# A change to a kernel

A Trainium2 kernel in raw Bass. Each change is traced through the code before it is run; then its result is given, and at the end why.

## The inputs

From the reference program:

~~~python
D_MODEL = 1024
BATCH = 1
SEQ = 2048
DEPTH = 2
DEC_BATCH = 8
DEC_SEQ = 1
PAST_LEN = 4096
PAGE_SIZE = 128
HEAD_DIM = 64
GROUP_W = D_MODEL // 4
CONV_W = GROUP_W
CONV_K = 3
RWKV_W = GROUP_W
RWKV_HEADS = RWKV_W // HEAD_DIM
LORA_W = 64
LORA_A = 64
RWKV_SHIFT_W = 3 * RWKV_W + LORA_W + LORA_A
MLA_HEADS = GROUP_W // HEAD_DIM
Q_RANK = 256
KV_RANK = 128
NOPE_DIM = 64
ROPE_DIM = 32
V_DIM = HEAD_DIM
MLA_W = MLA_HEADS * V_DIM
N_MEM = 256
MEM_HEADS = 4
MEM_W = MEM_HEADS * HEAD_DIM
D_MIX = CONV_W + RWKV_W + MLA_W + MEM_W
IN_SPLITS = (CONV_W, CONV_W, CONV_W, CONV_W, RWKV_SHIFT_W, RWKV_W, Q_RANK, KV_RANK, ROPE_DIM, MLA_W, MEM_W, MEM_W)
D_IN = 4 * CONV_W + RWKV_SHIFT_W + RWKV_W + Q_RANK + KV_RANK + ROPE_DIM + MLA_W + 2 * MEM_W
RWKV_SPLITS = (RWKV_W, RWKV_W, RWKV_W, LORA_W, LORA_A)
Q_BLOCK = 128
RMS_EPS = 1e-6
LNX_EPS = 64e-5
ROPE_BASE = 10000.0
DECAY_SCALE = 0.6065306597
MLA_SCALE = (NOPE_DIM + ROPE_DIM) ** -0.5
NEG_INF = -1e30
~~~

The reference program's inputs, by name, type and shape:

~~~text
x_prompt: float32 [1, 2048, 1024]
x_sample: float32 [8, 1, 1024]
cache_ckv: float32 [2, 320, 128, 128]
cache_krope: float32 [2, 320, 128, 32]
cache_mem_k: float32 [2, 8, 256, 4, 64]
cache_mem_v: float32 [2, 8, 256, 4, 64]
state_conv: float32 [2, 8, 2, 256]
state_rwkv_shift: float32 [2, 8, 896]
state_rwkv: float32 [2, 8, 4, 64, 64]
page_table: int32 [8, 32]
mem_prompt: float32 [1, 256, 1024]
pre_norm_g: float32 [2, 1024]
post_norm_g: float32 [2, 1024]
w_in: float32 [2, 1024, 3360]
w_out: float32 [2, 1024, 1024]
conv_w: float32 [2, 3, 256]
rwkv_mu: float32 [2, 896]
rwkv_w0: float32 [2, 256]
rwkv_w2: float32 [2, 64, 256]
rwkv_a0: float32 [2, 256]
rwkv_a2: float32 [2, 64, 256]
rwkv_k_k: float32 [2, 256]
rwkv_k_a: float32 [2, 256]
rwkv_r_k: float32 [2, 4, 64]
rwkv_lnx_g: float32 [2, 256]
rwkv_lnx_b: float32 [2, 256]
mla_q_norm_g: float32 [2, 256]
mla_w_uq: float32 [2, 256, 384]
mla_kv_norm_g: float32 [2, 128]
mla_w_uk: float32 [2, 128, 4, 64]
mla_w_uv: float32 [2, 128, 4, 64]
mem_norm_g: float32 [2, 1024]
w_mem_k: float32 [2, 1024, 256]
w_mem_v: float32 [2, 1024, 256]
~~~

## The kernel

This version passes the check below. Parts that the changes do not touch are left out, as marked.

~~~python
from contextlib import ExitStack
import concourse.bass as bass
import numpy as np
from concourse import mybir
F32 = mybir.dt.float32
BF16 = mybir.dt.bfloat16
I32 = mybir.dt.int32
ALU = mybir.AluOpType
ACT = mybir.ActivationFunctionType
AX = mybir.AxisListType.X
MULT, ADD, SUB, POW, MAX, MIN = ALU.mult, ALU.add, ALU.subtract, ALU.pow, ALU.max, ALU.min
P = 128
# ... lines 13 to 15 left out
S = 2048
NS = 8
T = 256
NB = S // T
IT = NB + 1
C = 64
HD = 64
NH = 4
# ... lines 24 to 26 left out
NM = 256
KC = 512
DECAY = 0.6065306597
EPS, LN_EPS = 1e-6, 64e-5
MLA_SCALE = (NOPE + RD) ** -0.5
MEM_SCALE = HD ** -0.5
NEG = -1e30
STEPS = sum((b // 2 + 1) * 8 for b in range(NB))
GROUPS = [("wlal", 1792, 128), ("k", 1280, 256), ("r", 1024, 256), ("v", 1536, 256), ("ckv", 2432, 192),
          ("qd", 2176, 256), ("mq", 2848, 256), ("cx", 512, 256), ("cc", 256, 256), ("cb", 0, 256),
          ("cg", 768, 256), ("rg", 1920, 256), ("ag", 2592, 256), ("mg", 3104, 256)]
NG = len(GROUPS)
TILES = [(g, i, 128 * i, min(128, w - 128 * i)) for g, (_, _, w) in enumerate(GROUPS) for i in range((w + 127) // 128)]
NTILES = len(TILES)
BY_ACT = {"wlal", "k", "r", "v", "ckv", "qd", "mq", "cx"}
ACT_TILES = [t for t, x in enumerate(TILES) if GROUPS[x[0]][0] in BY_ACT]
LAST = [max(t for t, x in enumerate(TILES) if x[0] == g) for g in range(NG)]
# ... lines 44 to 83 left out
def rope_tables():
    half = RD // 2
    inv = np.power(np.float32(10000.0), (-np.arange(half, dtype=np.float32) / np.float32(half)))
# ... lines 87 to 91 left out
    def __init__(self, l, block, m=None, e=None):
        self.m, self.e = m, e
        self.l, self.block, self.prompt = l, block, block is not None
        self.px = l * IT + block + 1 if self.prompt else l * IT
        self.ot = l * IT + (block if self.prompt else NB)
# ... lines 97 to 102 left out
        self.steps = 0
        self.turns = self.prompt and block + 1 < NB
class Sig:
    def __init__(self, ctx, nc, name, n, base=0):
        self.h, self.n, self.base = ctx.enter_context(nc.semaphore(name)), n, base
    def at(self, it, k):
        return it * self.n + (k + self.base)
def build_program(nc, a):
    ctx = ExitStack()
    with ctx:
# ... lines 113 to 126 left out
        mix = sb("mix", [P, 8, T])
# ... lines 128 to 132 left out
        mq = sb("mq", [P, 2, T])
# ... lines 134 to 136 left out
        memKT = sb("memKT", [P, 2, NM])
# ... lines 138 to 152 left out
        Ls = sb("Ls", [P, 2, T]); eP = sb("eP", [P, 2, T]); Bp = sb("Bp", [P, 2, T]); Kt = sb("Kt", [P, 2, T])
# ... lines 154 to 158 left out
        XX = sb("XX", [P, NH, 2, P])
# ... lines 160 to 175 left out
        PP = [ctx.enter_context(nc.psum_tensor(f"bank{i}", [P, 512], F32)) for i in range(8)]
# ... lines 177 to 186 left out
        Pm = [Sm[:, :, :].rearrange("p a (b t) -> p (a b) t", b=2), OO[:, :, :].rearrange("p (q b) t -> p q (b t)", b=2)]
        PTm = [PT, XX[:, :, :, :].rearrange("p h a t -> p (h a t)").rearrange("p (q i t) -> p q i t", q=2, i=4)]
        mst = [[st[:, 16 + 4 * i:20 + 4 * i] for i in range(4)], [ml[:, i, 0:4] for i in range(4)]]
# ... lines 190 to 194 left out
        OT = XX[:, :, :, :].rearrange("p h a t -> p h (a t)")
# ... lines 196 to 228 left out
        ident, bones, ones = K("ident"), K("bones"), K("ones")
# ... lines 230 to 260 left out
        s_pj = sig("projected", NTILES, base=1)
        s_pa = sig("projection_read", NTILES)
# ... lines 263 to 311 left out
        s_lv = sig("variance_summed", 1)
# ... lines 313 to 316 left out
        s_ar = sig("probs_transposed_read", STEPS)
# ... lines 318 to 323 left out
        s_uvr = sig("attention_gated", 1)
        s_ms = sig("mem_scores_done", 2)
        s_mx = sig("mem_max_ready", 2)
        s_me = sig("mem_exp_done", 2)
        s_mn = sig("mem_probs_ready", 2)
# ... lines 329 to 331 left out
        s_mix = sig("mixed_ready", 1)
# ... lines 333 to 339 left out
        s_rw = sig("square_root_wanted", 2)
# ... lines 341 to 373 left out
        def prompt_loop(eng, body, l):
            for m in range(NB // 2):
                for e in range(2):
                    body(Block(l, m * 2 + e, m, e), m, e)
        def chunk_width(B, kc, s):
# ... lines 379 to 384 stand in the diff
            return steps_before(B.l, B.m, B.e) + (B.m + 1) * 8
        @blk.sync
        def _(sp):
# ... lines 388 to 392 left out
            for l in range(L):
# ... lines 394 to 398 left out
                sp.wait_ge(s_pj.h, s_pj.at(l * NB, 0))
# ... lines 400 to 443 left out
                def block(B):
                    rope_rows(B)
                    for g in range(2 if B.block else 0, NG):
# ... lines 447 to 451 left out
                        if g == 6 and B.turns:
                            sp.wait_ge(s_od.h, s_od.at(B.ot, 0))
# ... lines 454 to 460 left out
                def store_rows(ot, tok):
                    sp.wait_ge(s_of.h, s_of.at(ot, 1))
                    o = xres[l + 1:l + 2, bass.ds(tok, T), :].rearrange("a (t p) d -> p (a t) d", p=P)
                    sp.dma_start(o, xin[:, :, :]).then_inc(s_od.h, 16)
                def memory_rows(u, it):
                    sp.wait_ge(s_lvr.h, s_lvr.at(it, 1))
                    b = u % NS
                    sp.dma_start(dmk[:, :, :], a["cache_mem_k"][sl, b].rearrange("a (t p) h d -> p (a t) (h d)", p=P)).then_inc(s_dml.h, 16)
# ... lines 469 to 475 stand in the diff
                        sp.dma_start(win[:, g % 2, k0:k1, 0:w], src[:, k0:k1, :]).then_inc(s_wi[g % 2].h, 16)
                def out_weights(it, i):
                    sp.wait_ge(s_wou.h, s_wou.at(it, max(i - 1, 0)))
                    k = OUT_ORDER[i]
                    sp.dma_start(wout[:, i % 2, :], a["w_out"][sl, k * P:(k + 1) * P, :].rearrange("a p n -> (a p) n")).then_inc(s_wo[i % 2].h, 16)
                def prompt_block(B, m, e):
# ... lines 482 to 490 stand in the diff
                        sp.wait_ge(s_od.h, s_od.at(B.ot, 0))
                    src = xres[sl, bass.ds(B.tok, T), :].rearrange("a (t p) d -> p (a t) d", p=P)
                    sp.dma_start(xin[:, :, :], src).then_inc(s_xl.h, 16)
                    for i in range(5, KD):
                        out_weights(B.ot, i)
                    if B.block == 0:
                        B = Block(l, None)
                        rope_rows(B)
                        sp.wait_ge(s_mo.h, s_mo.at(l * NB, 1))
# ... lines 500 to 513 left out
                sp.wait_ge(s_wou.h, s_wou.at(B.ot, 0))
                last_weights(0)
                last_weights(1)
                sp.wait_ge(s_od.h, s_od.at(B.ot, 0))
# ... lines 518 to 524 left out
        def _(pe):
            def mm(out, lhsT, rhs, start=True, stop=True):
                return pe.matmul(out, lhsT, rhs, start=start, stop=stop, skip_group_check=True)
            def tr(out, in_, w):
                return pe.transpose(out, in_, ident[0:w, 0:w])
            def transpose_rows(sig_in, sig_out, it, tiles, w, k):
                for j in range(tiles):
                    pe.wait_ge(sig_in.h, sig_in.at(it, j + 1))
                    for dt in range(KD):
                        c = (dt % 2) * T + j * P
                        last = tr(PP[dt // 2][:, c:c + w], xn[0:w, dt * P:(dt + 1) * P], w)
                    last.then_inc(sig_out.h, k)
            def turn_x(px, j, k=1, bank=6):
                if j and bank == 6:
                    pe.wait_ge(s_hT.h, s_hT.at(px, j))
                pe.wait_ge(s_xn.h, s_xn.at(px, j + k))
                for dt in range(KD):
                    last = tr(PP[bank + dt // 4][:, (dt % 4) * P:(dt % 4 + 1) * P], xn[:, dt * P:(dt + 1) * P], P)
                last.then_inc(s_xt.h, k)
            def halves(bank, n, parts=P):
# ... lines 545 to 551 stand in the diff
                    if f == 64:
                        pe.wait_ge(s_kc.h, s_kc.at(B.ip, 1))
                    if 4 <= t < 15:
                        pe.wait_ge(s_pa.h, s_pa.at(B.ip, t - 3))
                    elif t == 15:
                        pe.wait_ge(s_rw.h, s_rw.at(B.it, 1))
                    elif t == 19:
# ... lines 559 to 564 stand in the diff
                    last = mm(PP[bank][0:f, 0:T + B.ns], win[:, g % 2, k, c:c + f], hT[:, k, 0:T + B.ns], k == 0, k == KD - 1)
                if k1 == KD:
                    last.then_inc(s_pj.h, 1)
# ... lines 568 to 578 left out
            def rest(B, n):
                for s in range(B.steps, B.steps + n):
                    if s < 16:
                        tile(B, 17 + s // 8, s % 8, s % 8 + 1)
                    elif s < 24:
                        h, t = (s - 16) // 2, s % 2
                        if s % 4 == 0:
                            pe.wait_ge(s_qn.h, s_qn.at(B.it, 1))
                            pe.wait_ge(s_pa.h, s_pa.at(B.ip, 18 + h // 2))
                        q = mm(PP[6 + h // 2][:, (h % 2) * T:(h % 2 + 1) * T], wuq[:, t, h, :], qd[:, t, :], t == 0, t == 1)
                        if s % 4 == 3:
                            q.then_inc(s_qp.h, 1)
                    elif s < 28:
                        h = s - 24
                        if h == 0:
                            pe.wait_ge(s_qpr.h, s_qpr.at(B.it, 1))
                        q = mm(PP[6][64 * (h % 2):64 * (h % 2) + 64, (h // 2) * T:(h // 2 + 1) * T], wukn[:, h * NOPE:(h + 1) * NOPE], ckr[:, :])
                        if h == 3:
                            q.then_inc(s_ql.h, 1)
                    elif s < 32:
                        j = (s - 28) // 2
                        if s == 28:
                            pe.wait_ge(s_qpr.h, s_qpr.at(B.it, 2))
                            pe.wait_ge(s_krr.h, s_krr.at(B.it, 1))
                        if s % 2 == 0:
                            tr(PP[7][:, j * P:(j + 1) * P], ckr[:, j * P:(j + 1) * P], P)
                        else:
                            q = tr(PP[7][:, T + j * RD:T + (j + 1) * RD], krr[:, j * P:(j + 1) * P], RD)
                        if s == 31:
                            q.then_inc(s_kr.h, 1)
                    else:
                        tile(B, 19 + (s - 32) // 8, s % 8, s % 8 + 1)
                B.steps += n
# ... lines 612 to 619 left out
            def lora(B):
                pe.wait_ge(s_of.h, s_of.at(B.ot if B.prompt else B.l * IT + 1, 0))
# ... lines 622 to 627 left out
            def key_norms(B):
                pe.wait_ge(s_sq.h, s_sq.at(B.it, 1))
                mm(halves(6, B.n), bones, T2[:, :, 0:B.n]).then_inc(s_sqd.h, 1)
# ... lines 631 to 635 left out
            def bonus(B):
                pe.wait_ge(s_sq.h, s_sq.at(B.it, 3))
                mm(halves(3 if B.prompt else 6, B.n), bones, T2[:, :, 0:B.n]).then_inc(s_sqd.h, 1)
# ... lines 639 to 663 left out
            def rwkv_chunks(B):
                ip = B.ip
                pe.wait_ge(s_pa.h, s_pa.at(ip, 15))
# ... lines 667 to 729 left out
                rest(B, 4)
                pe.wait_ge(s_bor.h, s_bor.at(B.it, 1))
                grams(1)
                rest(B, 4)
                natural(1)
                rest(B, 12)
                for lev in range(5):
                    first_product(lev, 0)
# ... lines 738 to 747 stand in the diff
                        if n == 0:
                            pe.wait_ge(s_xxr.h, s_xxr.at(ip, 9))
# ... lines 750 to 778 left out
                        for p in range(2):
                            for h in range(2):
                                o = PP[4 + c][half(h), p * 64:(p + 1) * 64]
                                mm(o, nats[j][half(c), p, 0, half(h)], gram[j][half(c), 2 * p + h, 2, :], False, False)
# ... lines 783 to 789 stand in the diff
                    kc, s = kc + s // 8, s % 8
                    h, j, w = s % NH, s // NH, chunk_width(B, kc, s)
                    mm(PP[score_bank(s)][:, 0:w], Q96[:, h, j * P:(j + 1) * P],
                       keysT[:, h, kc * KC:kc * KC + w]).then_inc(s_as.h, 1)
                def turn(kc, s):
                    kc, s = kc + s // 8, s % 8
                    pe.wait_ge(s_ae.h, n0 + (kc * 8 + (s + 1)))
                    if kc * 8 + s >= 2:
                        pe.wait_ge(s_ar.h, n0 + (kc * 8 + (s - 1)))
# ... lines 799 to 801 left out
                def values(kc, s):
                    pe.wait_ge(s_ar.h, n0 + (kc * 8 + (s + 1)))
# ... lines 804 to 809 left out
                def step(kc, ahead):
                    for s in range(8):
                        if s + 1 < 8 or ahead:
                            turn(kc, s + 1)
                        if s + 4 < 8 or ahead:
                            scores(kc, s + 4)
                        values(kc, s)
# ... lines 817 to 823 stand in the diff
                for kc in range(m + 1):
# ... lines 825 to 872 stand in the diff
                values(1).then_inc(s_mo.h, 1)
            def group_norm(B, part):
                if part == 0:
                    if B.prompt:
                        pe.wait_ge(s_yr.h, s_yr.at(B.ip, 4))
                    else:
                        pe.wait_ge(s_sy.h, s_sy.at(B.l, 1))
                    if B.prompt:
                        pe.wait_ge(s_ar.h, steps_done(B))
# ... lines 882 to 893 stand in the diff
                    if B.prompt:
                        pe.wait_ge(s_wo[i0 % 2].h, s_wo[i0 % 2].at(B.ip, 16 * (i0 // 2 + 1)))
                    elif i0 == 0:
                        pe.wait_ge(s_wos.h, s_wos.at(B.l, s_wos.n))
                    wo = wout[:, i0 % 2, :] if B.prompt else woutd[i0]
# ... lines 899 to 928 left out
            def decode(n, slot):
# ... lines 930 to 951 left out
                def scores(half):
                    pe.wait_ge(s_dtr.h, s_dtr.at(n, 10 if half else 5))
                    out = [PP[7][32 * j:32 * j + 32, half * P:(half + 1) * P] for j in range(4)]
                    for c in range(4):
                        for j in range(4):
                            mm(out[j], QLz[:, 32 * c:32 * c + 32], kTs[j][:, c * P:(c + 1) * P], c == 0, False)
                    for j in range(4):
                        last = mm(out[j], QRz[:, b, :], krT[half][:, j * P:(j + 1) * P], False, True)
                    last.then_inc(s_ds.h, 1)
# ... lines 961 to 999 left out
                elif slot == 8:
                    pe.wait_ge(s_dm1.h, s_dm1.at(n, 1))
                    tr(PP[7][0:8, 384:512], sd[:, 0:8], P).then_inc(s_dmt.h, 1)
# ... lines 1003 to 1065 left out
        def _(v):
            def drain():
                v.drain()
            def scalars(ap, n):
                return ap.unsqueeze(2).broadcast_to([ap.shape[0], ap.shape[1], n])
# ... lines 1071 to 1081 left out
            def halves(bank, n, parts=P):
                return PP[bank][0:parts, :].rearrange("p (a t) -> p a t", a=2)[:, :, 0:n]
# ... lines 1084 to 1088 left out
            def seen_tiles(B, k):
                if B.prompt:
                    v.wait_ge(s_pa.h, s_pa.at(B.ip, k))
# ... lines 1092 to 1112 left out
            def rwkv_prepare(B):
# ... lines 1114 to 1140 left out
                else:
                    v.tensor_copy(Ls[:, :, 0:n], s_).then_inc(s_sg.h, 1)
# ... lines 1143 to 1152 left out
                v.tensor_scalar(sqn[:, 1, 0:n], PP[7][:, T:T + n], 1.0 / 256, EPS, MULT, ADD).then_inc(s_rw.h, 1)
# ... lines 1154 to 1189 left out
            def bonus(B):
                n = B.n
                v.wait_ge(s_sqd.h, s_sqd.at(B.it, 3))
                v.tensor_tensor(bon[:, :, 0:n], halves(3 if B.prompt else 6, n), pr[:, 4:6, 1:1 + n], MULT).then_inc(s_bor.h, 1)
# ... lines 1194 to 1232 left out
            def convolution(B, part):
                if part < 2:
                    convolve(T, [[u[:, p, 0:T], u[:, p, 1:1 + T]] for p in range(2)], (part,))
                    return
                v.tensor_copy(u[:, :, 0:2], u[:, :, T:T + 2])
                seen_tiles(B, 19)
                v.tensor_tensor(mix[:, 0:2, :], mix[:, 0:2, :], T3[:, :, :], MULT)
                v.wait_ge(s_ge.h, s_ge.at(B.ip, 1))
                v.scalar_tensor_tensor(sw[:, :, :], sw[:, :, :], 1.0, aa[:, :, :], ADD, MULT)
                drain()
                v.scalar_tensor_tensor(mix[:, 0:2, :], mix[:, 0:2, :], 0.5, sw[:, :, :], MULT, MULT)
            def gate(B, i, g):
                x = mix[:, 2 + 2 * i:4 + 2 * i, :]
                v.wait_ge(s_ge.h, s_ge.at(B.ip, i + 2))
                v.scalar_tensor_tensor(x, g[:, :, :], 1.0, x, ADD, MULT)
# ... lines 1248 to 1270 left out
            def rwkv_chunks(B):
# ... lines 1272 to 1299 left out
                for lev in range(5):
# ... lines 1301 to 1303 left out
                    if lev < 2:
# ... lines 1305 to 1312 stand in the diff
                        d = PP[4 + j][:, :].rearrange("p (h k t) -> p k h t", h=NH, k=2)[:, 0:k, :, :]
                        v.tensor_tensor(XI[j][:, 0:k, :, :], XI[j][:, 0:k, :, :], d, SUB).then_inc(s_xxr.h, 1)
                    drain()
                for j in range(2):
                    for c in range(2):
                        Q = slice(64 * c, 64 * c + 64)
                        n = j * 2 + c
                        t = j * P + c * 64 + 63
                        v.tensor_tensor(Sd[:, :, :], BD[:, :, :], eP[:, :, t:t + 1].broadcast_to([P, 2, HD]), MULT)
                        v.wait_ge(s_x0.h, s_x0.at(ip, n + 1))
                        for h in range(2):
# ... lines 1324 to 1330 stand in the diff
                        drain()
                        v.wait_ge(s_su.h, s_su.at(ip, n + 1))
                        for p in range(2):
                            last = v.scalar_tensor_tensor(BD[:, p, :], PP[2][:, p * HD:(p + 1) * HD], eP[:, p, t:t + 1], Sd[:, p, :], MULT, ADD)
                        last.then_inc(s_sur.h, 1)
                        drain()
            def centre(B):
# ... lines 1338 to 1340 left out
                v.scalar_tensor_tensor(y, halves(2, n), -1.0 / HD, y, MULT, ADD)
                drain()
                v.tensor_tensor(T2[:, :, 0:n], y, y, MULT).then_inc(s_lc.h, 1)
# ... lines 1344 to 1350 stand in the diff
                v.wait_ge(s_rd.h, s_rd.at(B.it, 2))
                v.reciprocal(t, t)
# ... lines 1353 to 1365 left out
            def attention(B, l, m, e):
                n0 = steps_before(l, m, e)
                def masked_max(kc, s):
                    kc, u = kc + s // 8, s % 8
                    w, bank = chunk_width(B, kc, u), PP[score_bank(u)]
# ... lines 1371 to 1382 left out
                def accumulate(kc, s):
                    v.wait_ge(s_av.h, n0 + (kc * 8 + (s + 1) + s_av.base))
                    if kc == 0:
                        v.tensor_copy(OO[:, s, :], PP[4 + s % 2][:, 0:R]).then_inc(s_ao.h, 1)
# ... lines 1387 to 1406 left out
                v.reciprocal(ml[:, 2, :], ml[:, 1, :])
                drain()
                v.tensor_tensor(OO[:, :, :], OO[:, :, :], scalars(ml[:, 2, :], P), MULT).then_inc(s_on.h, 1)
            def gate_attention(B):
                n = B.n
                v.wait_ge(s_uv.h, s_uv.at(B.ot, 1))
                for p in range(2):
# ... lines 1414 to 1435 stand in the diff
                v.wait_ge(s_os.h, s_os.at(it, 1))
# ... lines 1437 to 1528 left out
            def decode_max(n):
# ... lines 1530 to 1534 left out
                v.tensor_tensor(sd[:, 0:4], sd[:, 0:4], sns[:, b, :], MAX).then_inc(s_dm1.h, 1)
# ... lines 1536 to 1560 left out
            def sample_memory(l):
# ... lines 1562 to 1571 left out
                v.tensor_copy(st[:, 47:48], st[:, 46:47]).then_inc(s_mix.h, 1)
# ... lines 1573 to 1581 left out
            for l in range(L):
# ... lines 1583 to 1616 left out
                    sample_gates(B, 3, 6)
                    drain()
# ... lines 1619 to 1633 stand in the diff
                        B = Block(l, None)
                        sample_begin(B)
# ... lines 1636 to 1652 left out
                v.tensor_copy(fst[0:HD, 3 * P:5 * P], PP[1][0:HD, 0:2 * P]).then_inc(s_fpr.h, 1)
# ... lines 1654 to 1664 left out
        def _(act):
# ... lines 1666 to 1672 left out
            for l in range(L):
# ... lines 1674 to 1679 left out
                def memory_out():
                    act.wait_ge(s_mem["kvr"].h, s_mem["kvr"].at(l, 1))
                    for j in range(2):
                        act.dma_start(a["mem_k"][sl, j * P:(j + 1) * P, :].rearrange("a m c -> (a m) c"), T1[:, j, :]).then_inc(s_mem["out"].h, 16)
                        act.dma_start(a["mem_v"][sl, j * P:(j + 1) * P, :].rearrange("a m c -> (a m) c"), memV[:, j, :]).then_inc(s_mem["out"].h, 16)
# ... lines 1685 to 1696 left out
                def take_h(px, j, cols, k=1, bank=6):
                    act.wait_ge(s_xt.h, s_xt.at(px, j + k))
                    w = cols.stop - cols.start
                    for dt in range(KD):
                        last = act.mul(hT[:, dt, cols], PP[bank + dt // 4][:, (dt % 4) * P:(dt % 4) * P + w], V("pre", dt))
                    last.then_inc(s_hT.h, k)
                def tile_cols(j):
# ... lines 1704 to 1710 stand in the diff
                    if f == 64:
                        act.activation(krp[:, :], PP[bank][RD:2 * RD, 0:T], ACT.Copy)
                    act.activation(o, PP[bank][0:o.shape[0], 0:T], ACT.Copy).then_inc(s_pa.h, 1)
                def begin(B):
                    it, n, w = B.it, B.n, min(B.n, P)
                    dst = {"wlal": pr[:, 6:7], "k": pr[:, 2:4], "r": pr[:, 0:2], "v": pr[:, 4:6], "qd": qd,
                           "mq": mq if B.prompt else smq, "cx": cxs}
                    def take(name):
                        for t, (g, i, c, f) in enumerate(TILES):
# ... lines 1720 to 1731 left out
                            else:
                                if f == 64:
                                    act.activation(krp[:, 0:n], sproj[RD:2 * RD, t, :], ACT.Copy)
                                act.activation(o, sproj[0:o.shape[0], t, :], ACT.Copy).then_inc(s_pas.h, 1)
                    def halves(bank, m, parts=P):
                        return PP[bank][0:parts, :].rearrange("p (a t) -> p a t", a=2)[:, :, 0:m]
# ... lines 1738 to 1764 left out
                    act.wait_ge(s_rw.h, s_rw.at(it, 1))
# ... lines 1766 to 1782 left out
                    act.activation(kro[0:n, 0, :], PP[6][0:n, 0:RD], ACT.Copy).then_inc(s_coe.h, 1)
# ... lines 1784 to 1786 left out
                def decode(n, t):
                    def keys(g, order):
                        act.wait_ge(s_dt.h, s_dt.at(n, order))
                        act.activation(kTs[g % 4], PP[4 + g % 2][:, :], ACT.Copy).then_inc(s_dtr.h, 1)
                    def rotary(half, order):
                        act.wait_ge(s_dt.h, s_dt.at(n, order))
                        act.activation(krT[half], PP[6][:, :], ACT.Copy).then_inc(s_dtr.h, 1)
# ... lines 1794 to 1799 left out
                    elif t == 3:
                        rotary(0, 5)
                        act.wait_ge(s_qb.h, s_qb.at(n, 1))
                        act.activation(flat3(SA), PP[7][:, 0:256], ACT.Copy).then_inc(s_qbr.h, 1)
# ... lines 1804 to 1810 left out
                    elif t == 6:
                        act.wait_ge(s_ds.h, s_ds.at(n, 2))
                        act.activation(dS, PP[7][:, 0:2 * P], ACT.Copy).then_inc(s_dsr.h, 1)
                    elif t == 9:
# ... lines 1815 to 1821 left out
                        act.activation(sd[:, 56:64], sd[:, 40:48], ACT.Exp, scale=MEM_SCALE).then_inc(s_dxe.h, 1)
# ... lines 1823 to 1838 left out
                def variance_root(B):
                    act.wait_ge(s_rw.h, s_rw.at(B.it, 2))
                    act.activation(T1[:, :, 0:B.n], T1[:, :, 0:B.n], ACT.Sqrt).then_inc(s_rd.h, 1)
                def block(B, m, e):
# ... lines 1843 to 1846 left out
                    def natural(j):
                        act.wait_ge(s_nt.h, s_nt.at(ip, j + 1))
                        for p in range(2):
                            act.activation(nats[j][:, p, :, :], PP[4 + p][:, 0:3 * P].rearrange("p (a t) -> p a t", t=P), ACT.Copy).then_inc(s_ntr.h, 1)
                    def queries(i):
# ... lines 1852 to 1856 left out
                        act.activation(Q96[NOPE:NOPE + RD, H, :], x[NOPE + RD:P], ACT.Copy).then_inc(s_qpr.h, 1)
                    def level(lev):
                        for j in range(2):
                            act.wait_ge(s_q.h, s_q.at(ip, lev * 2 + j + 1))
                            if lev:
                                act.wait_ge(s_xx.h, s_xx.at(ip, (lev - 1) * 2 + j + 1))
                            act.activation(Qs[j], PP[2 * j][:, 0:T].rearrange("p (a t) -> p a t", t=64), ACT.Copy).then_inc(s_qrd.h, 1)
                    def rwkv_out(n):
                        act.wait_ge(s_y.h, s_y.at(ip, n + 1))
                        if n == 0:
                            act.wait_ge(s_cv.h, s_cv.at(ip, 1))
                        act.activation(yy[:, :, n * 64:(n + 1) * 64], PP[4 + n % 2][:, 0:P].rearrange("p (a t) -> p a t", a=2), ACT.Copy).then_inc(s_yr.h, 1)
                    def gate(x, g):
                        act.drain()
                        act.activation(g[:, :, :], x, ACT.Tanh, scale=0.5).then_inc(s_ge.h, 1)
                    natural(0)
                    take_tile(B, 17, mix[:, 0, :])
                    natural(1)
                    take_tile(B, 18, mix[:, 1, :])
                    if B.block == 1:
                        act.wait_ge(s_sts.h, s_sts.at(l, s_sts.n))
# ... lines 1878 to 1889 stand in the diff
                    act.activation(kro[:, :, :], PP[7][:, T:T + 2 * RD].rearrange("p (a t) -> p a t", a=2), ACT.Copy).then_inc(s_krt.h, 1)
                    act.wait_ge(s_krt.h, s_krt.at(ip, 1))
# ... lines 1892 to 1919 stand in the diff
                        w = chunk_width(B, kc, u)
                        act.wait_ge(s_an.h, n0 + (kc * 8 + (u + 1)))
                        act.activation(Sm[:, u % 2, 0:w], PP[score_bank(u)][:, 0:w], ACT.Exp, bias=ml[:, 3, u:u + 1],
                                       scale=MLA_SCALE, accum_out=ml[:, 5, u:u + 1])
                        act.activation(ml[:, 4, u:u + 1], ml[:, 0, u:u + 1], ACT.Exp, bias=ml[:, 3, u:u + 1], scale=-1.0).then_inc(s_ae.h, 1)
                    def take(kc, s):
# ... lines 1926 to 1928 left out
                        act.activation(PT[:, s % 2, 0:k, :], PP[2 + s % 2][:, 0:k * P].rearrange("p (a t) -> p a t", a=k), ACT.Copy).then_inc(s_ar.h, 1)
# ... lines 1930 to 1935 left out
                    for kc in range(m):
                        step(kc, True)
# ... lines 1938 to 1956 stand in the diff
                        normalise(B.px + 1, 1)
                        take_h(B.px + 1, 1, tile_cols(1), bank=2)
# ... lines 1959 to 1995 left out
                for h in range(NH):
                    c = 3 * P + h * HD
                    act.dma_start(a["st_p"][sl, h].rearrange("a i j -> (a i) j"), fst[0:HD, c:c + 64]).then_inc(s_state.h, 16)
# ... lines 1999 to 2002 left out
        def _(pool):
# ... lines 2004 to 2096 left out
~~~

## The check

Each version is built for the chip and then run in the instruction-level simulator with its race detector on. The run must end, and the outputs must be finite and agree with the reference within bounds. A version can fail by a data race, a semaphore race, a deadlock, NaN or inf, wrong values, a read of memory that it has not written, or a refusal by the build. The simulator fills memory that was never written with NaN and refuses most reads of bytes that still belong to an earlier tile.

## Change 1, to the kernel above

~~~diff
--- before.py
+++ after.py
@@ -379,6 +379,8 @@
             return min(KC, (2 * B.block + s // NH + 1) * P - kc * KC)
         def score_bank(s):
             return (0, 1, 6, 7)[s % 4]
+        def tile_bank(t):
+            return t % 4 if t < 15 else 6 + (t - 15) % 2 if t < 25 else 3
         def steps_before(l, m, e):
             return l * STEPS + (m + e) * (m + 1) * 8
         def steps_done(B):
@@ -469,7 +471,10 @@
                     sp.dma_start(dmv[:, :, :], a["cache_mem_v"][sl, b].rearrange("a (t p) h d -> p (a t) (h d)", p=P)).then_inc(s_dml.h, 16)
                 def in_weights(ip, g):
                     _, c0, w = GROUPS[g]
-                    sp.wait_ge(s_pj.h, s_pj.at(ip, 0 if g < 2 else LAST[g - 2] + 1))
+                    if g < 2:
+                        sp.wait_ge(s_pj.h, s_pj.at(ip - 1, LAST[NG - 2 + g] + 1) if ip % NB else s_pj.at(ip, 0))
+                    else:
+                        sp.wait_ge(s_pj.h, s_pj.at(ip, LAST[g - 2] + 1))
                     w = 160 if GROUPS[g][0] == "ckv" else w
                     src = a["w_in"][sl, :, c0:c0 + w].rearrange("a (k p) n -> p (a k) n", p=P)
                     for k0, k1 in ([(0, KD)] if c0 else [(1, KD), (0, 1)]):
@@ -482,9 +487,11 @@
                     block(B)
                     if B.block + 1 < NB:
                         in_weights(B.ip + 1, 0)
+                    for i in range(2, 4):
+                        out_weights(B.ot, i)
+                    if B.block + 1 < NB:
                         in_weights(B.ip + 1, 1)
-                    for i in range(2, 5):
-                        out_weights(B.ot, i)
+                    out_weights(B.ot, 4)
                     if B.turns:
                         sp.wait_ge(s_xn.h, s_xn.at(B.px + 1, 2))
                     else:
@@ -545,7 +552,7 @@
                 return PP[bank][0:parts, :].rearrange("p (a t) -> p a t", a=2)[:, :, 0:n]
             def tile(B, t, k0=0, k1=KD):
                 g, i, c, f = TILES[t]
-                bank = t % 4 if t < 15 else 6 + (t - 15) % 2
+                bank = tile_bank(t)
                 if k0 == 0:
                     if i == 0:
                         pe.wait_ge(s_wi[g % 2].h, s_wi[g % 2].at(B.ip, loads_of_slot(g)))
@@ -559,6 +566,10 @@
                         pe.wait_ge(s_qla.h, s_qla.at(B.it, 1))
                     elif t == 20:
                         pe.wait_ge(s_krt.h, s_krt.at(B.ip, 1))
+                    elif t == 25:
+                        pe.wait_ge(s_ar.h, steps_done(B))
+                    elif t == 26:
+                        pe.wait_ge(s_pa.h, s_pa.at(B.ip, t))
                     elif t > 16:
                         pe.wait_ge(s_pa.h, s_pa.at(B.ip, t - 1))
                 for k in range(k0, k1):
@@ -738,10 +749,10 @@
                     first_product(lev, 1)
                     if lev == 0:
                         values_of_chunks()
-                    rest(B, 4)
+                    rest(B, 3)
                     second_product(lev, 0)
                     second_product(lev, 1)
-                    rest(B, 4)
+                    rest(B, 3)
                 for j in range(2):
                     for c in range(2):
                         n = j * 2 + c
@@ -783,7 +794,7 @@
                                 last = mm(o, SA[half(c), p, half(h)], gram[j][half(c), 2 * p + h, 0, :], False, True)
                         last.then_inc(s_y.h, 1)
                         rest(B, 2)
-                rest(B, 96 - B.steps)
+                rest(B, 80 - B.steps)
             def attention(B, l, m, e):
                 n0 = steps_before(l, m, e)
                 def scores(kc, s):
@@ -817,7 +828,7 @@
                 pe.wait_ge(s_kvd.h, s_kvd.at(B.it, 1))
                 pe.wait_ge(s_qla.h, s_qla.at(B.it, 1))
                 pe.wait_ge(s_krt.h, s_krt.at(B.ip, 1))
-                pe.wait_ge(s_pa.h, s_pa.at(B.ip, NTILES))
+                pe.wait_ge(s_pa.h, s_pa.at(B.ip, NTILES - 2))
                 for s in range(4):
                     scores(0, s)
                 turn(0, 0)
@@ -825,48 +836,50 @@
                     step(kc, kc < m)
             def attention_out(B):
                 if B.prompt:
+                    memory_scores(B, 0)
+                    memory_scores(B, 1)
                     group_norm(B, 0)
                     pe.wait_ge(s_on.h, s_on.at(B.ip, 1))
                     for j in range(2):
                         for h in range(NH):
-                            last = tr(PP[6 + j][:, h * P:(h + 1) * P], OO[:, j * NH + h, :], P)
+                            last = tr(PP[4 + j][:, h * P:(h + 1) * P], OO[:, j * NH + h, :], P)
                     last.then_inc(s_ot.h, 1)
-                    group_norm(B, 1)
+                    tile(B, 25)
                 pe.wait_ge(s_otr.h, s_otr.at(B.ot, 1))
                 for h in range(NH):
                     last = mm(PP[4 + h // 2][64 * (h % 2):64 * (h % 2) + 64, 0:B.n], wuv[:, 64 * h:64 * h + 64],
                               (OT if B.prompt else sOT)[:, h, 0:B.n])
                 last.then_inc(s_uv.h, 1)
+                if B.prompt:
+                    group_norm(B, 1)
+                    tile(B, 26)
+            def memory_scores(B, j):
+                J = slice(j * P, (j + 1) * P)
+                for h in range(2):
+                    q = slice(64 * h, 64 * h + 64)
+                    for p in range(2):
+                        last = mm(PP[6 * j + h][:, p * NM:(p + 1) * NM], mq[q, p, J], memKT[q, p, :])
+                last.then_inc(s_ms.h, 1)
             def memory(B):
-                def scores(j):
-                    J = slice(j * P, (j + 1) * P)
-                    for h in range(2):
-                        q = slice(64 * h, 64 * h + 64)
-                        for p in range(2):
-                            last = mm(PP[4 * j + h][:, p * NM:(p + 1) * NM], mq[q, p, J], memKT[q, p, :])
-                    last.then_inc(s_ms.h, 1)
                 def turn(j):
-                    if j == 0:
-                        pe.wait_ge(s_rw.h, s_rw.at(B.it, 2))
                     pe.wait_ge(s_mn.h, s_mn.at(B.ip, j + 1))
-                    b0 = 2 - 2 * j
+                    b0 = 6 * j
                     for q in range(4):
                         for t in range(2):
                             last = tr(PP[b0 + q // 2][:, (q % 2) * T + t * P:(q % 2) * T + (t + 1) * P],
                                       Pm[j][:, q, t * P:(t + 1) * P], P)
                     last.then_inc(s_mt.h, 1)
                 def values(j):
+                    if j == 0:
+                        pe.wait_ge(s_rw.h, s_rw.at(B.it, 2))
                     pe.wait_ge(s_mtr.h, s_mtr.at(B.ip, j + 1))
                     for h in range(2):
                         for p in range(2):
                             for t in range(2):
-                                last = mm(PP[6][64 * h:64 * h + 64, p * T + j * P:p * T + (j + 1) * P],
+                                last = mm(PP[2][64 * h:64 * h + 64, p * T + j * P:p * T + (j + 1) * P],
                                           memV[:, t, (2 * p + h) * 64:(2 * p + h) * 64 + 64],
                                           PTm[j][:, h, 2 * p + t, :], t == 0, t == 1)
                     return last
-                scores(0)
-                pe.wait_ge(s_uvr.h, s_uvr.at(B.ip, 1))
-                scores(1)
                 turn(0)
                 turn(1)
                 values(0)
@@ -882,12 +895,14 @@
                     mm(halves(2, B.n), bones, yy[:, :, 0:B.n]).then_inc(s_lm.h, 1)
                 else:
                     pe.wait_ge(s_lc.h, s_lc.at(B.it, 1))
-                    mm(halves(3, B.n), bones, T2[:, :, 0:B.n]).then_inc(s_lv.h, 1)
+                    mm(halves(2, B.n), bones, T2[:, :, 0:B.n]).then_inc(s_lv.h, 1)
             def project_out(B):
                 w = min(B.n, P)
                 if B.turns:
                     turn_x(B.px + 1, 0, bank=0)
                 pe.wait_ge(s_mix.h, s_mix.at(B.ot, 1))
+                if B.prompt:
+                    pe.wait_ge(s_uvr.h, s_uvr.at(B.ip, 1))
                 for i0, k in enumerate(OUT_ORDER):
                     if B.turns and i0 == 3:
                         turn_x(B.px + 1, 1, bank=2)
@@ -1305,8 +1320,6 @@
                         convolution(B, lev)
                     elif lev < 4:
                         rotary(B, lev - 2)
-                    else:
-                        convolution(B, 2)
                     for j in range(2):
                         v.wait_ge(s_xx.h, s_xx.at(ip, lev * 2 + j + 1))
                         k = 2 if lev < 4 else 1
@@ -1324,7 +1337,9 @@
                             o = T + j * P
                             last = v.tensor_copy(X0[Q, :, 64 * h:64 * h + 64], PP[1 + 2 * h][Q, o:o + P].rearrange("p (a t) -> p a t", a=2))
                         last.then_inc(s_x0r.h, 1)
-                        if n == 2:
+                        if n == 1:
+                            convolution(B, 2)
+                        elif n == 3:
                             gate(B, 0, Ls)
                         v.wait_ge(s_sa.h, s_sa.at(ip, n + 1))
                         v.tensor_scalar(SA[Q, :, :], PP[0][Q, 0:T].rearrange("p (a t) -> p a t", a=2), -1.0, None, MULT).then_inc(s_sar.h, 1)
@@ -1344,7 +1359,7 @@
             def variance(B):
                 n = B.n
                 v.wait_ge(s_lv.h, s_lv.at(B.it, 1))
-                v.tensor_scalar(T1[:, :, 0:n], halves(3, n), 1.0 / HD, LN_EPS, MULT, ADD).then_inc(s_rw.h, 1)
+                v.tensor_scalar(T1[:, :, 0:n], halves(2, n), 1.0 / HD, LN_EPS, MULT, ADD).then_inc(s_rw.h, 1)
             def rwkv_finish(B):
                 n = B.n
                 y, t = yy[:, :, 0:n], T1[:, :, 0:n]
@@ -1414,22 +1429,22 @@
                     last = v.scalar_tensor_tensor(mx(B)[:, 4 + p, 0:n], mx(B)[:, 4 + p, 0:n], 0.5, PP[4 + p][:, 0:n], MULT, MULT)
                 if B.prompt:
                     last.then_inc(s_uvr.h, 1)
-            def memory(B):
-                for j in range(2):
-                    top, neg, _, _ = mst[j]
-                    v.wait_ge(s_ms.h, s_ms.at(B.ip, j + 1))
-                    for h in range(2):
-                        v.tensor_reduce(top[:, 2 * h:2 * h + 2], halves(4 * j + h, T), AX, MAX)
-                    drain()
-                    v.tensor_scalar(neg, top, -MEM_SCALE, None, MULT).then_inc(s_mx.h, 1)
-                for j in range(2):
-                    _, _, total, inv = mst[j]
-                    v.wait_ge(s_me.h, s_me.at(B.ip, j + 1))
-                    v.reciprocal(inv, total)
-                    drain()
-                    v.tensor_tensor(Pm[j], Pm[j], scalars(inv, T), MULT).then_inc(s_mn.h, 1)
+            def memory_max(B, j):
+                top, neg, _, _ = mst[j]
+                v.wait_ge(s_ms.h, s_ms.at(B.ip, j + 1))
+                for h in range(2):
+                    v.tensor_reduce(top[:, 2 * h:2 * h + 2], halves(6 * j + h, T), AX, MAX)
+                drain()
+                v.tensor_scalar(neg, top, -MEM_SCALE, None, MULT).then_inc(s_mx.h, 1)
+            def memory_norm(B, j):
+                _, _, total, inv = mst[j]
+                v.wait_ge(s_me.h, s_me.at(B.ip, j + 1))
+                v.reciprocal(inv, total)
+                drain()
+                v.tensor_tensor(Pm[j], Pm[j], scalars(inv, T), MULT).then_inc(s_mn.h, 1)
+            def memory_out(B):
                 v.wait_ge(s_mo.h, s_mo.at(B.ip, 1))
-                v.scalar_tensor_tensor(mix[:, 6:8, :], mix[:, 6:8, :], 0.5, halves(6, T), MULT, MULT).then_inc(s_mix.h, 1)
+                v.scalar_tensor_tensor(mix[:, 6:8, :], mix[:, 6:8, :], 0.5, halves(2, T), MULT, MULT).then_inc(s_mix.h, 1)
             def residual(B):
                 w, it = min(B.n, P), B.ot
                 v.wait_ge(s_xl.h, s_xl.at(it, 16))
@@ -1619,15 +1634,19 @@
                 def block(B, m, e):
                     rwkv_prepare(B)
                     rwkv_chunks(B)
-                    gate(B, 1, Kt)
                     attention_begin(B)
                     attention(B, l, m, e)
+                    memory_max(B, 0)
+                    memory_max(B, 1)
                     centre(B)
-                    drain()
+                    gate(B, 1, Kt)
+                    memory_norm(B, 0)
+                    gate_attention(B)
+                    memory_norm(B, 1)
                     variance(B)
                     gate(B, 2, Bp)
-                    gate_attention(B)
-                    memory(B)
+                    drain()
+                    memory_out(B)
                     rwkv_finish(B)
                     residual(B)
                     if B.block == 0:
@@ -1704,7 +1723,7 @@
                     return slice(j * P, (j + 1) * P)
                 def take_tile(B, t, o):
                     f = TILES[t][3]
-                    bank = t % 4 if t < 15 else 6 + (t - 15) % 2
+                    bank = tile_bank(t)
                     act.wait_ge(s_pj.h, s_pj.at(B.ip, t + 1))
                     if B.ns:
                         act.activation(sproj[0:f, t, :], PP[bank][0:f, T:T + NS], ACT.Copy)
@@ -1878,12 +1897,12 @@
                     queries(0)
                     level(0)
                     queries(1)
+                    level(1)
                     act.wait_ge(s_ql.h, s_ql.at(B.it, 1))
                     for h in range(2):
                         last = act.activation(keysT[0:NOPE, h:h + 3:2, bass.ds(B.tok, T)],
                                               PP[6][64 * h:64 * h + 64, :].rearrange("p (a t) -> p a t", a=2), ACT.Copy)
                     last.then_inc(s_qla.h, 1)
-                    level(1)
                     act.wait_ge(s_kr.h, s_kr.at(B.it, 1))
                     act.wait_ge(s_co.h, s_co.at(B.it, 0))
                     act.activation(ckvN[:, bass.ds(B.block * 2, 2), :], PP[7][:, 0:T].rearrange("p (a t) -> p a t", a=2), ACT.Copy)
@@ -1892,28 +1911,25 @@
                     for out, src in ((a["ckv"], ckvN[:, bass.ds(B.block * 2, 2), :]), (a["krope"], kro[:, :, :])):
                         act.dma_start(out[sl, bass.ds(B.tok, T), :].rearrange("a (t p) c -> p (a t) c", p=P), src).then_inc(s_co.h, 16)
                     level(2)
+                    level(3)
                     take_tile(B, 19, aa[:, 0, :])
-                    level(3)
+                    level(4)
                     take_tile(B, 20, aa[:, 1, :])
                     gate(aa[:, :, :], sw)
-                    level(4)
-                    take_tile(B, 21, mix[:, 2, :])
                     if B.turns:
                         sum_squares(B.px + 1)
                     rwkv_out(0)
-                    take_tile(B, 22, mix[:, 3, :])
-                    gate(mix[:, 2:4, :], Ls)
+                    take_tile(B, 21, mix[:, 2, :])
                     rwkv_out(1)
                     if B.turns:
                         normalise(B.px + 1, 0)
+                    take_tile(B, 22, mix[:, 3, :])
+                    gate(mix[:, 2:4, :], Ls)
+                    rwkv_out(2)
                     take_tile(B, 23, mix[:, 4, :])
-                    rwkv_out(2)
+                    rwkv_out(3)
                     take_tile(B, 24, mix[:, 5, :])
                     gate(mix[:, 4:6, :], Kt)
-                    rwkv_out(3)
-                    for p in range(2):
-                        take_tile(B, 25 + p, mix[:, 6 + p, :])
-                    gate(mix[:, 6:8, :], Bp)
                     n0 = steps_before(l, m, e)
                     def probs(kc, s):
                         kc, u = kc + s // 8, s % 8
@@ -1938,19 +1954,21 @@
                     step(m, False)
                     act.wait_ge(s_ot.h, s_ot.at(ip, 1))
                     for j in range(2):
-                        last = act.activation(OT[:, :, j * P:(j + 1) * P], PP[6 + j][:, :].rearrange("p (h t) -> p h t", h=NH), ACT.Copy)
+                        last = act.activation(OT[:, :, j * P:(j + 1) * P], PP[4 + j][:, :].rearrange("p (h t) -> p h t", h=NH), ACT.Copy)
                     last.then_inc(s_otr.h, 1)
                     for j in range(2):
                         act.wait_ge(s_mx.h, s_mx.at(ip, j + 1))
                         for q in range(4):
-                            last = act.activation(Pm[j][:, q, :], PP[4 * j + q // 2][:, (q % 2) * T:(q % 2) * T + T], ACT.Exp,
+                            last = act.activation(Pm[j][:, q, :], PP[6 * j + q // 2][:, (q % 2) * T:(q % 2) * T + T], ACT.Exp,
                                                   bias=mst[j][1][:, q:q + 1], scale=MEM_SCALE, accum_out=mst[j][2][:, q:q + 1])
                         last.then_inc(s_me.h, 1)
+                        take_tile(B, 25 + j, mix[:, 6 + j, :])
                     for j in range(2):
                         act.wait_ge(s_mt.h, s_mt.at(ip, j + 1))
                         for q in range(2):
-                            last = act.activation(PTm[j][:, q, :, :], PP[2 - 2 * j + q][:, :].rearrange("p (a t) -> p a t", a=4), ACT.Copy)
+                            last = act.activation(PTm[j][:, q, :, :], PP[6 * j + q][:, :].rearrange("p (a t) -> p a t", a=4), ACT.Copy)
                         last.then_inc(s_mtr.h, 1)
+                    gate(mix[:, 6:8, :], Bp)
                     variance_root(B)
                     if B.turns:
                         take_h(B.px + 1, 0, tile_cols(0), bank=0)
~~~

### Trace

1. Hunks in order.
   - `tile_bank(t)`: t 25 and 26 move to bank 3.
   - `in_weights`: groups 0 and 1 of the next block wait on `s_pj` separately.
   - SP: the group 1 load sits between out weights 3 and 4.
   - PE `tile`: waits added for t 25 and 26.
   - `rest` in the levels goes 4+4 to 3+3, and the final total goes from 96 to 80.
   - PE attention waits for `NTILES - 2`.
   - `attention_out`: memory scores come first (banks 0, 1, 6, 7), `OO` turns into banks 4, 5, tiles 25 and 26 and `group_norm(B, 1)` are interleaved.
   - `memory`: turns use banks 0, 1 and 6, 7; values use bank 2.
   - The variance sum moves to bank 2, and `project_out` waits on `s_uvr`.
   - DVE: `convolution(B, 2)` moves to n=1, gate 0 to n=3, and memory is split in three.
   - ACT: level and tile order changes, and the last gate comes after the `s_mtr` copies.

2. Weights. The tiles are wlal 0, k 1-2, r 3-4, v 5-6, ckv 7-8, qd 9-10, mq 11-12, cx 13-14, cc 15-16, cb 17-18, cg 19-20, rg 21-22, ag 23-24, mg 25-26. `NTILES` is 27. Group 0 waits for `at(ip-1, 25)`, so tile 24 is finished with slot 0. Group 1 waits for `at(ip-1, 27)`, which is (ip-1)*27+28, equal to `at(ip, 0)`. At ip%NB = 0 the old wait stands. Slot reuse is ordered.

3. Can SP lock up? Out weight 2 waits for `s_wou` 1, weight 3 for 2, then group 1 loads, then weight 4 waits for 3. PE `project_out` consumes weights 0 to 2 without next-block weights. Its `turn_x` at i0=3 needs `s_xn` from ACT, not group 1. No cycle.

4. `rest` counts. Steps 0-15 are tiles 17-18, step 23 ends `qp`, 27 `ql`, 31 `kr`, and 32-79 are tiles 19-24. So 80 is the right end. The printed rests before the levels are 4+4+12 = 20; lines 667 to 729 are left out. With 20, the count is 26, 32, 38, 44, 50 after levels 0 to 4.
   - ACT `queries(1)` before `level(1)` needs 24, and 26 are done.
   - The `s_ql` wait needs 28, more than 26, and `level(1)` was moved ahead of it.
   - `s_kr` before `level(2)` needs 32, and 32 are done.
   - `take_tile` 19 before `level(4)` needs 40, and 44 are done; it now follows `level(3)`, where only 38 would be ready.
   - Tile 20 needs 48 before `rwkv_out(0)`, and 50 are done.

5. Does PE block on ACT? Step 32 (tile 19) waits for `s_qla`, which now follows `level(1)`. With 20 at the start, step 32 falls in level 2, after level 1's `s_q`. Step 40 waits for `s_krt` in level 3; that follows `level(1)` too. More unseen rests before the levels would disturb this, but the ACT moves match 20.

6. Chunk loop. DVE n=1 `convolution(B, 2)` waits for `s_ge` 1 (48 steps), which is met. `gate(B, 0, Ls)` at n=3 waits for `s_ge` 2, that is tile 22 (64 steps) and `rwkv_out(1)`. PE has 50 plus the rests of chunks 0 to 2; only `rest(B, 2)` per chunk is printed and lines 750-778 are left out. About five per chunk are needed by then. This stays a residual doubt. The same lines must keep the total at or below 80.

7. Memory scores. Banks 0, 1, 6, 7 held attention scores. The last `turn` waits for the last `s_ae`, and ACT's exp follows `s_an` from the DVE max, so both readers are finished. DVE `memory_max` reads `6*j+h`: 0, 1, 6, 7, the same banks. `mst[1]` is `ml` rows 0-3: DVE overwrites rows 0 and 1 after `s_on`'s drained chain, and every ACT exp using row 3 preceded `s_ae`.

8. Aliases. `Pm[0]` is `Sm`; its last reader is PE's turn, before `s_ms` 1, `s_mx` 1. `Pm[1]` is `OO`; ACT waits on `s_ot` first, so the transposes have read it. `OT` and `PTm[1]` share `XX`: the uv matmuls precede `turn(1)` on PE, and the Trainium skill's tensor page says matmuls complete in program order, so `s_mt` 2 covers them. `PTm[0]` is `PT`, whose attention values precede on PE.

9. Banks 4 and 5. `OO` transposes follow `s_on`, after `accumulate` has read. The uv matmul waits for `s_otr`, after ACT's copy. `project_out` waits for `s_uvr`, after `gate_attention` has read both. Closed.

10. Bank 3. Tile 25 waits for `s_ar` at `steps_done`, so the attention probabilities there are read. Tile 26 waits for `s_pa` 26, tile 25 taken. `turn_x(..., bank=2)` uses banks 2 and 3 after `s_mix`, which follows `s_ge` 4 and hence tile 26's read. Where `B.turns`, `hT` is next rewritten by `take_h` after `s_xt`, later on PE than tile 26.

11. Bank 2. `group_norm(B, 0)` writes, `centre` reads, then `s_lc` admits part 1. `variance` reads before `s_rw` 2, on which `values(0)` waits. `memory_out` reads before `s_mix`. The PSUM page asks for ordering per bank and quadrant, and each engine handoff has it.

12. Cycle in the tail? ACT: `s_otr`, exp 0, tile 25, exp 1, tile 26, then `s_mt`. PE: tile 25, uv, group norm 1, tile 26, turns. DVE: max 0 and 1, centre, gate 1, norm 0, `gate_attention`, norm 1, variance, gate 2. Tile 26 needs take 25, which needs `s_mx` 1; group norm 1 needs centre, which needs only `s_lm`. Gate 2 needs `s_mt` 2, which needs norm 1, earlier on DVE. `values(0)` needs variance, which precedes gate 2. All progress.

13. Turns and drains. Turn 0 rewrites banks 0, 1 after `s_mn` 1, following exp 0. `turn_x(bank=0)` follows `s_mtr` 1. Gate 1 to `gate_attention` has the drain in `memory_norm`; gate 2 to `memory_out` has an explicit one. `s_ge` orders 1 to 4 match `i + 2`.

14. Weighing: no fault appears in the printed lines. The riskiest new access is bank 3 by tile 26 followed by `turn_x`, closed by the `s_pa` 26 wait and `s_mix`. The remaining risk is a deadlock if the unseen rest counts are too small or too large. The forecast is a pass.

Verdict before the run: it passes the check (chance of passing: 79 in 100).

### Result

The version passed the check. It also gave the right result on a Trainium2 chip.

## Why change 1 passed

A near version deadlocked:

~~~text
DeadlockException: Deadlock detected!
simulate(): machine quiescent with 44 timeline(s) still parked — deadlock:
  core 0 I-140: parked on SemWait { wait: SyncWait { sync_type: semaphore, id: 137, ant_name: Some("projected"), wait_mode: sem_ge_imm, wait_value: Some(22), wait_reg: None }, receive_overhead_ns: 0 }
  core 0 I-1757: parked on SemWait { wait: SyncWait { sync_type: semaphore, id: 175, ant_name: Some("inverse_first_read"), wait_mode: sem_ge_imm, wait_value: Some(9), wait_reg: None }, receive_overhead_ns: 29 }
[cut]
~~~

From that version to this one (the hunks that bear on the fault; 4 others are left out):

~~~diff
--- before.py
+++ after.py
@@ -1912,23 +1912,23 @@
                         act.dma_start(out[sl, bass.ds(B.tok, T), :].rearrange("a (t p) c -> p (a t) c", p=P), src).then_inc(s_co.h, 16)
                     level(2)
+                    level(3)
                     take_tile(B, 19, aa[:, 0, :])
-                    level(3)
+                    level(4)
                     take_tile(B, 20, aa[:, 1, :])
                     gate(aa[:, :, :], sw)
-                    level(4)
-                    take_tile(B, 21, mix[:, 2, :])
                     if B.turns:
                         sum_squares(B.px + 1)
                     rwkv_out(0)
-                    take_tile(B, 22, mix[:, 3, :])
-                    gate(mix[:, 2:4, :], Ls)
+                    take_tile(B, 21, mix[:, 2, :])
                     rwkv_out(1)
                     if B.turns:
                         normalise(B.px + 1, 0)
+                    take_tile(B, 22, mix[:, 3, :])
+                    gate(mix[:, 2:4, :], Ls)
+                    rwkv_out(2)
                     take_tile(B, 23, mix[:, 4, :])
-                    rwkv_out(2)
+                    rwkv_out(3)
                     take_tile(B, 24, mix[:, 5, :])
                     gate(mix[:, 4:6, :], Kt)
-                    rwkv_out(3)
                     n0 = steps_before(l, m, e)
                     def probs(kc, s):
~~~

The riskiest place is the RWKV levels, where PE now issues only `rest(B, 3)` twice per level while ACT alternates between feeding the inverse and taking tiles. Tile 20 is complete after 48 rest steps. Counting the printed rests as 20 before the levels, PE has 44 after level 3, 47 after the first rest of level 4, and 50 after the second.

The near version ran `level(3)`, then `take_tile(B, 20, aa[:, 1, :])` and its gate, and only then `level(4)`. Its message shows "projected" parked at 22, which is `1 + 21`, the completion of tile 20 (ACT's take and SP's wait for group 12 have the same value). It also shows "inverse_first_read" parked at 9, which only the first increment of `level(4)` supplies. PE, likely the engine parked there, stops at 47 steps, one short of tile 20. ACT will not reach `level(4)` until that tile arrives.

Here `level(4)` stands before `take_tile(B, 20, aa[:, 1, :])`, so PE gets its reads, finishes the level at 50 steps, and tile 20 exists. The rule comes from the code: each engine block waits in its own order, so ACT must give what PE needs before awaiting later PE work. The PE line that waits on the read is left out; the message supplies it. The chip run of this version was also right; the near version on a chip was not run.

The trace in hindsight. Step 4 decided it: tile 20 needs 48, and 50 are done once `level(4)` no longer waits behind it. One phrase there is false: for tile 19 before `level(3)`, "where only 38 would be ready". The near version kept that order and still reached the wait for 9, so at least 40 steps were ready; with the count of 20, the first rest of level 3 makes 41. The comparison of 28 with 26 for `s_ql` leaves out the same half level: the first rest of level 1 makes 29, so by this count that move was not needed to avoid a deadlock. The 20 in steps 4 and 5 and "About five per chunk" in step 6 rested on left-out lines. The pass settles that the chunk rests are enough for `gate(B, 0, Ls)` and that `rest(B, 80 - B.steps)` is not overrun in a harmful way in this run.

To carry over. When filler work between dependent PE products is thinned, recount the filler finished at each PE wait, half-level points included, and check that ACT supplies that wait before it takes a tile that needs a higher count.
